# A change to a kernel

A Trainium2 kernel in raw Bass. Each change is traced through the code before it is run; then its result is given, and at the end why.

## The inputs

From the reference program:

~~~python
D_MODEL = 1024
BATCH = 1
SEQ = 512
DEPTH = 1
DEC_BATCH = 1
DEC_SEQ = 256
PAST_LEN = 128
SSM_EXPAND = 2
D_INNER = SSM_EXPAND * D_MODEL
SSM_HEAD_DIM = 64
SSM_HEADS = D_INNER // SSM_HEAD_DIM
SSM_GROUPS = 8
HEADS_PER_GROUP = SSM_HEADS // SSM_GROUPS
D_STATE = 128
CONV_K = 5
CHUNK = 128
CONV_CH = D_INNER + 2 * SSM_GROUPS * D_STATE
DT_MIN = 1e-3
DT_MAX = 1e-1
POOL_WIDTH = D_MODEL
POOL_WINDOWS = (2, 4, 8, 16)
POOL_GROUPS = len(POOL_WINDOWS)
POOL_GROUP_DIM = POOL_WIDTH // POOL_GROUPS
N_EXPERTS = 16
CAPACITY_FACTOR = 2
EXPERT_FF = 2816
EPS = 1e-6
IN_COLS = D_INNER + CONV_CH + 2 * SSM_HEADS + POOL_WIDTH + 2 * D_MODEL
kernel_name = "hybrid_ssd_pool_ec_encoder"
~~~

## The kernel

This version passes the check below. Parts that the changes do not touch are left out, as marked.

~~~python
from contextlib import ExitStack
import concourse.bass as bass
from concourse import mybir
F32 = mybir.dt.float32
F32R = mybir.dt.float32r
I32 = mybir.dt.int32
U32 = mybir.dt.uint32
ALU = mybir.AluOpType
ACT = mybir.ActivationFunctionType
AX_X = mybir.AxisListType.X
P = 128
D = 1024
KD = D // P
SEQS = (512, 256)
T = sum(SEQS)
NT = T // P
NTP = SEQS[0] // P
G = 8
H = 4
# ... lines 20 to 31 left out
LAST = (14, 15, 16, 17, 18, 19, "p3", 20, 21, "p2", 22, "p1", 23, "p0")
# ... lines 33 to 35 left out
E = 16
CAPS = tuple(2 * s // E for s in SEQS)
SLOTS = sum(CAPS)
ROWS = 32 + E
FT = 2816 // P
BLOCKS = (4, 4, 4, 4, 3, 3)
# ... lines 42 to 50 stand in the diff
EPS = 1e-6
ACUM, DT, DTDE, DS, DC = range(5)
LOG_TERMS = 9
DEC = 3
# ... lines 55 to 58 left out
def chunk_col(c):
    return c * P + (4 if c >= NTP else 0)
# ... lines 61 to 66 left out
class Steps:
    def __init__(self, eng, sem, base=0):
        self.eng, self.sem, self.base, self.n = eng, sem, base, 0
    def __call__(self, ins):
        ins.then_inc(self.sem, 1)
        self.n += 1
        self.eng.wait_ge(self.sem, self.base + self.n)
class Alloc:
    def __init__(self, nc, ctx, held=None, cleared=()):
        self.nc, self.ctx, self.held, self.cleared = nc, ctx, held or ctx, list(cleared)
    def sb(self, name, shape, dt=F32):
        return self.ctx.enter_context(self.nc.sbuf_tensor(name, shape, dt))
    def ps(self, name, shape):
        return self.ctx.enter_context(self.nc.psum_tensor(name, shape, F32))
    def sem(self, name):
        return self.cleared.pop() if self.cleared else self.held.enter_context(self.nc.semaphore(name))
    def sems(self, *names):
        return [self.sem(n) for n in names]
def load_part(sp, A, raw, s_raw, c):
    b, part = divmod(c, 3)
    e, i = divmod(b, NB)
    w = BLOCKS[i] * D
# ... lines 89 to 95 stand in the diff
        h_hi, h_lo, edge, pscale, nw, fo, raw, wx_hi, wx_lo = held
        with ExitStack() as scan:
            b = Alloc(nc, scan)
            room = b.sb("room", [P, 4 * 2 * POOL_IN])
# ... lines 100 to 103 left out
            with ExitStack() as first:
                e = Alloc(nc, first)
                x_rows = e.sb("x_rows", [P, NT, D])
# ... lines 107 to 135 left out
        with ExitStack() as proj:
            up_a = Alloc(nc, proj)
            gt = up_a.sb("g_tab", [P, 2, 3, T])
            y_hi, y_lo = [None] * G, [None] * G
            y_hi[G - 1], y_lo[G - 1], y_hi[G - 2] = (up_a.sb(n, [P, 2, T], F32R) for n in ("y_hi7", "y_lo7", "y_hi6"))
            pool_room = up_a.sb("pool_room", [P, 1216])
# ... lines 142 to 151 stand in the diff
        wo_hi_t, wo_lo_t = (a.sb(n, [P, KD - 2, D], F32R) for n in ("wo_hi", "wo_lo"))
        nffn = a.sb("nffn", [P, D])
        a.sb("rest", [P, (4864 - 4 * D - 4 * KD * E - 32 * 5) // 4])
        wo_raw57 = a.sb("wo_raw57", [P, 3, D])
        pblk = a.sb("pblk", [P, NT - NTP, ROWS])
        pt, left = (a.sb(n, [ROWS, SEQS[0]]) for n in ("pt", "left"))
        tops = a.sb("tops", [ROWS, CAPS[0]])
        place = a.sb("place", [ROWS, CAPS[0]], U32)
        picks = a.sb("picks", [ROWS, CAPS[0]])
        sel = a.sb("sel", [P, NT - NTP, P])
# ... lines 162 to 168 stand in the diff
        out_buf = (fo[:], yt[:].rearrange("p i n -> p (i n)"))
        pad = room[:, 0:2 * CONV_IN].rearrange("p (s n) -> p s n", s=2)
        th = room[:, 2 * CONV_IN:2 * CONV_IN + 2 * CONV_OUT].rearrange("p (s n) -> p s n", s=2)
# ... lines 172 to 180 left out
        off_banks = a.ps("off_banks", [P, 1024])
# ... lines 182 to 195 left out
        p_o = pp
        p_t = off_banks
        p_l = ptr_bank
        p_s = pdg_bank
        p_list = off_banks[0:CAPS[0], 512:512 + E]
        p_first = off_banks[:, 0:CAPS[1]]
        m_par, s_ysp, s_wh, s_wl = a.sems("m_par", "s_ysp", "s_wh", "s_wl")
        s_raw = a.sems("s_raw0", "s_raw1")
# ... lines 204 to 221 left out
        s_x, s_xa, s_h2 = (a.sems(f"{n}0", f"{n}1") for n in ("r_x", "r_xa", "r_h2"))
        m_c, m_n, m_pr, m_pr2, s_woh, s_wol, s_wrn, s_init = a.sems(
            "r_c", "r_n", "r_pr", "r_pr2", "r_woh", "r_wol", "r_wrn", "r_init")
        s_o, s_x2, s_sq2, s_rs2, s_h, s_t, s_ht, s_l, s_mx, s_nb, s_e, s_den, s_pr = a.sems(
            "r_o", "r_x2", "r_sq", "r_rs", "r_h", "r_t", "r_ht", "r_l", "r_mx", "r_nb", "r_e", "r_den", "r_prob")
        s_pb, s_pt, s_cp, s_ch, s_picks, s_ia, s_idx, s_sel = a.sems(
# ... lines 228 to 236 left out
        prepared = (*m_x, *m_xT, m_small, m_const, m_ident, m_nmix, s_wdn, s_rb, s_ssq, s_rstd, s_rows, s_hT, s_dt, s_dve, s_act, s_cum, s_cumT, s_copy,
# ... lines 238 to 257 left out
        def last_outputs(x):
            at = LAST.index(x)
# ... lines 260 to 264 left out
        def ssm_weight(n):
            return 8 * G - 2 + len(LAST) + n
# ... lines 267 to 305 left out
        def _(sp):
            def load_xT(k):
                sp.dma_start(hT[:, k], A["xT"][k]).then_inc(m_xT[k], 16)
# ... lines 309 to 311 left out
            for m in range(2):
                sp.dma_start(raw[:, m], A["w_x"][0, m]).then_inc(s_raw[m], 16)
            load_xT(1)
            load_xT(2)
            sp.dma_start(ident[:], A["ident"]).then_inc(m_ident, 16)
# ... lines 317 to 321 left out
            def load(n, src):
                if n >= 2:
                    sp.wait_ge(s_wl, n - 1)
                sp.dma_start(raw[:, n % 2, 0:width(n)], src).then_inc(s_raw[n % 2], 16)
# ... lines 326 to 360 left out
            for k in range(2, 5):
                sp.dma_start(wo_raw[k], A["w_o"][k]).then_inc(s_wo[k], 16)
# ... lines 363 to 365 left out
            for k in range(5, KD):
                sp.dma_start(wo_raw[k], A["w_o"][k]).then_inc(s_wo[k], 16)
            sp.wait_ge(s_ml, KD)
            for t in range(2):
# ... lines 370 to 375 stand in the diff
                    sp.dma_start(probs_of(0, NTP), prob[:, 0:NTP]).then_inc(m_pr, 16)
                sp.wait_ge(s_x2, t + 1)
                sp.dma_start(xa[t * P:(t + 1) * P, :], x2[:, t % 2, :]).then_inc(s_xa[t % 2], 16)
                if t + 2 < NT:
# ... lines 380 to 392 stand in the diff
                if not (is0(gs) and c < DEC):
                    pool.wait_ge(s_y, 6 * gs + (c - DEC + 1))
                elif c == 0:
                    pool.wait_ge(m_acs, 32)
                pool.dma_start(dec[:, c % DEC].rearrange("p d h l -> p (d h) l"),
                               acs[gs * 2 * H:(gs + 1) * 2 * H, c * P:(c + 1) * P].partition_broadcast(P))\
# ... lines 399 to 437 left out
            def load_y(g):
                pool.dma_start(y_lo[g][:].bitcast(F32), ys[g]).then_inc(s_yld[g], 16)
            def load_gates(i):
                if i >= 2:
                    pool.wait_ge(s_ml, i - 1)
                pool.dma_start(gt[:, i % 2], gx[i].rearrange("k p t -> p k t")).then_inc(s_gt[i % 2], 16)
            def load_up(n):
# ... lines 445 to 447 left out
                for lo, hi, at in ((0, SEQS[0], POOL_AT[0]), (SEQS[0], T, POOL_AT[1])):
                    pool.dma_start(up[n % 2][:, :, at:at + hi - lo],
                                   us[2 * q:2 * q + 2, :, lo:hi].rearrange("i p t -> p i t")).then_inc(m_up[n % 2], 16)
# ... lines 451 to 456 left out
            pool.tensor_tensor(wdt[:], wdt[:], nmix[:].unsqueeze(2).to_broadcast([P, KD, NH]), ALU.mult).then_inc(s_wdn, 1)
# ... lines 458 to 503 left out
            pool.tensor_tensor(wr[:], wr[:], nffn_c[:].unsqueeze(2).to_broadcast([P, KD, E]), ALU.mult).then_inc(s_wrn, 1)
            pool.wait_ge(s_proj, summed(2 * KD - 1))
            pool.sem_inc(s_go, 1)
            for sem in prepared:
                pool.sem_clear(sem)
            pool.memset(pblk[:], -1.0).then_inc(s_init, 1)
            pool.memset(sel[:], 0.0).then_inc(s_init, 1)
            for t in range(NT):
                pool.wait_ge(s_sq2, t + 1)
# ... lines 513 to 516 left out
        def _(act):
            def high(n):
                act.wait_ge(s_raw[n % 2], 16 * (n // 2 + 1))
                if before(n):
                    act.wait_ge(s_proj, before(n))
                act.activation(unit(n, 0), raw[:, n % 2, 0:width(n)], ACT.Copy).then_inc(s_wh, 1)
            def fill_out(k):
# ... lines 524 to 526 left out
                if k < 8:
                    act.activation(out_buf[out_slot(n)], pp[k % 2][:, 0:T], ACT.Copy).then_inc(s_fe, 1)
# ... lines 529 to 551 left out
            def pooled_high(n):
                act.wait_ge(s_pool, n + 1)
                act.wait_ge(s_proj, mapped_in(POOL_ORDER[n - 1], 1) if n else projected(G - 1, 5))
                act.activation(pl_hi, pooled[1 - POOL_ORDER[n] % 2], ACT.Copy).then_inc(s_ph, 1)
# ... lines 556 to 583 left out
            def rows(gs, c):
# ... lines 585 to 590 left out
                act.activation(btok[:, c, :], ptr[:, 2, :], ACT.Copy).then_inc(s_xb, 1)
# ... lines 592 to 601 left out
            def square(gs, c):
# ... lines 603 to 607 left out
                act.activation(sqj[:], y[:, c, :], ACT.Square, accum_out=ssq[:, c:c + 1]).then_inc(s_sq, 1)
            def y_out(gy, c):
# ... lines 610 to 614 left out
                if c % YT == YT - 1:
                    act.wait_ge(s_yte, 6 * gy + c + 1)
                    act.dma_start(ys[gy][:, :, (c + 1 - YT) * P:(c + 1) * P], yt[:]).then_inc(s_ysp, 16)
# ... lines 618 to 631 left out
            def merged_high(i):
                act.wait_ge(s_mg, i + 1)
                act.activation(h_hi[:, i, :], gt[:, i % 2, 0, :], ACT.Copy).then_inc(s_mh, 1)
# ... lines 635 to 695 left out
            def last(gs, gy):
# ... lines 697 to 797 left out
                high(ssm_weight(2 * KD))
                high(ssm_weight(2 * KD + 1))
# ... lines 800 to 804 left out
            def wo_high(k):
                act.wait_ge(s_wo[k], 16)
                act.activation(wo_hi[k], wo_raw[k], ACT.Copy).then_inc(s_woh, 1)
            def row_square(t):
# ... lines 809 to 815 stand in the diff
                    act.wait_ge(s_l, t - 1)
                act.activation(hhT[:, t % 2].rearrange("p k n -> p (k n)"), p_t[:], ACT.Copy).then_inc(s_ht, 1)
            def softmax_exp(t):
                act.wait_ge(s_nb, 1 if t < NTP else 2)
                act.activation(prob[:, t, :], p_l[:, t * E:(t + 1) * E], ACT.Exp, bias=mxl[:, t:t + 1],
                               scale=rstd_r[:, t:t + 1], accum_out=den[:, t:t + 1]).then_inc(s_e, 1)
            def sums_out(lo, hi):
                for d, sign in enumerate((1.0, -1.0)):
                    rows_d = slice(d * G * H, (d + 1) * G * H)
                    ins = act.activation(acT[rows_d, lo:hi].rearrange("r c l -> r (c l)"), p_T[rows_d, 0:(hi - lo) * P],
                                         ACT.Copy, scale=sign)
                ins.then_inc(s_copy, 1)
            act.dma_start(nmix[:], A["norm_mix"]).then_inc(m_nmix, 16)
            def first_high(k):
                act.wait_ge(m_xT[k], 16)
                act.activation(h_hi[:, k, :], hT[:, k, :], ACT.Copy, scale=nmix[:, k:k + 1]).then_inc(s_hh, 1)
            def input_square(c):
                act.wait_ge(m_x[c], 16)
                act.activation(x_rows[:, c, :], x_rows[:, c, :], ACT.Square, accum_out=ssq_x[:, c:c + 1]).then_inc(s_ssq, 1)
# ... lines 835 to 845 left out
            for i, (lo, hi) in enumerate(parts):
                act.wait_ge(s_rows, i + 1)
                act.activation(rb[:, lo:hi], p_bc[:, lo:hi], ACT.Copy).then_inc(s_rb, 1)
            for i, (k, lo, hi) in enumerate(shares):
                act.wait_ge(s_hT, i + 1)
                act.activation(h_hi[:, k, lo:hi], hn[:, k, lo:hi], ACT.Copy).then_inc(s_hh, 1)
# ... lines 852 to 905 left out
        def _(pe):
            def channels(g, j, part):
                if part == 0:
# ... lines 909 to 912 left out
                    pe.wait_ge(s_wl, weight(g, j) + 1)
                rows(j, weight(g, j), part)
            def rows(slot, n, part):
# ... lines 916 to 922 left out
            def fill(k, part):
                if part == 0:
# ... lines 925 to 930 left out
                    pe.wait_ge(s_wl, fill_weight(k) + 1)
                rows(k if k < EARLY else EARLY + last_outputs(k), fill_weight(k), part)
            def pool_map(n, i):
                q = POOL_ORDER[n]
                at = last_outputs(f"p{q}") + i
                pe.wait_ge(s_fe, EARLY + at - 1)
                pe.wait_ge(s_wl, pool_weight(q) + 1)
# ... lines 938 to 945 left out
            def gate_rows(g, c):
                j, part = (4, c) if c < NTP else (5, c - NTP)
                if part == 0:
# ... lines 949 to 952 left out
                    pe.wait_ge(s_wl, weight(g, 5) + 1)
# ... lines 954 to 1093 left out
            def scan_out(gs, i):
                pe.wait_ge(*((s_fe, EARLY + OUTPUTS - 1 + i) if i < 2 else (s_ga, i - 1)))
                for half in range(2):
                    n = 2 * i + half
                    pe.wait_ge(s_wl, ssm_weight(n) + 1)
# ... lines 1099 to 1112 left out
            def keep_warm_in_groups(n, rows, to):
                for _ in range(n):
                    for g in range(3):
                        pe.matmul(to[32 * g:32 * (g + 1), 0:384], ident[:, 32 * g:32 * (g + 1)], rows[:, 0:384],
                                  start=True, stop=True)
                    for i in range(3):
                        pe.matmul(to[96:P, i * P:(i + 1) * P], ident[:, 32 * i:32 * (i + 1)], rows[:, 384:512],
                                  start=True, stop=True)
            def rows_out(t, k0, k1):
                if k0 == 0:
                    pe.wait_ge(*((s_ga, KD - 1 + t) if t < 2 else (s_x2, t - 1)))
                for k in range(k0, k1):
                    pe.wait_ge(s_ml, k + 1)
                    pe.wait_ge(*((s_wl, ssm_weight(2 * KD + k) + 1) if k < 2 else (s_wol, k - 1)))
                    for n in range(2):
                        cols = slice(n * 512, (n + 1) * 512)
                        for i, (m, w) in enumerate(three(h_hi, h_lo, wo_hi, wo_lo)):
                            mm = pe.matmul(p_o[t % 2][:, cols], m[:, k, t * P:(t + 1) * P], w[k][:, cols],
                                           start=(k == 0 and i == 0), stop=(k == KD - 1 and i == 2))
                if k1 == KD:
                    mm.then_inc(s_o, 1)
            def route(t):
                pe.wait_ge(s_x2, t + 1)
                if t:
                    pe.wait_ge(s_ht, t)
# ... lines 1138 to 1140 left out
            def logits(t):
                pe.wait_ge(s_wrn, 1)
                pe.wait_ge(s_ht, t + 1)
                for k in range(KD):
                    mm = pe.matmul(p_l[:, t * E:(t + 1) * E], hhT[:, t % 2, k, :], wr[:, k, :],
                                   start=(k == 0), stop=(k == KD - 1))
                mm.then_inc(s_l, 1)
            def residual():
# ... lines 1149 to 1155 left out
                logits(0)
                route(1)
                rows_out(2, 2, 4)
                logits(1)
                rows_out(2, 4, KD)
                rows_out(3, 0, 2)
                route(2)
                rows_out(3, 2, 4)
                logits(2)
                rows_out(3, 4, KD)
                rows_out(4, 0, 2)
# ... lines 1167 to 1199 stand in the diff
                        for sem, count in waits(j):
                            pe.wait_ge(sem, count)
                    for n0, n1 in parts:
                        if lo <= n0 and n1 <= hi:
                            for i, (w, h) in enumerate(three(wx_hi, wx_lo, h_hi, h_lo)):
# ... lines 1205 to 1258 left out
        def _(dve):
            def low(n):
                dve.wait_ge(s_wh, n + 1)
                dve.tensor_tensor(unit(n, 1), raw[:, n % 2, 0:width(n)], unit(n, 0).bitcast(F32), ALU.subtract)\
                   .then_inc(s_wl, 1)
# ... lines 1264 to 1579 left out
            def wo_low(k):
                dve.wait_ge(s_woh, k - 1)
                dve.tensor_tensor(wo_lo[k], wo_raw[k], wo_hi[k].bitcast(F32), ALU.subtract).then_inc(s_wol, 1)
            def add(t):
                dve.wait_ge(s_x[t % 2], 16 * (t // 2 + 1))
                dve.wait_ge(s_o, t + 1)
                if t >= 2:
                    dve.wait_ge(s_xa[t % 2], 16 * (t // 2))
                    dve.wait_ge(s_sq2, t - 1)
                    dve.wait_ge(s_t, t - 1)
                    dve.wait_ge(s_h, t - 1)
                dve.tensor_tensor(x2[:, t % 2, :], p_o[t % 2][:], xin[:, t % 2, :], ALU.add).then_inc(s_x2, 1)
            def norm(t):
                dve.wait_ge(s_rs2, 2 * t + 2)
                dve.wait_ge(s_x2, t + 1)
                if t == 0:
                    dve.wait_ge(m_n, 32)
                if t >= 2:
                    dve.wait_ge(s_h2[t % 2], 16 * (t // 2))
                dve.scalar_tensor_tensor(out=hh[:, t % 2, :], in0=x2[:, t % 2, :], scalar=rstd_r[:, t:t + 1],
                                         in1=nffn[:], op0=ALU.mult, op1=ALU.mult).then_inc(s_h, 1)
            def softmax(part, between=None):
                lo, hi = (0, NTP) if part == 0 else (NTP, NT)
                dve.wait_ge(s_l, hi)
                dve.wait_ge(s_rs2, 2 * hi)
                dve.tensor_reduce(mxl[:, lo:hi], p_l[:, lo * E:hi * E].rearrange("p (t e) -> p t e", t=hi - lo),
                                  AX_X, ALU.max, negate=True).then_inc(s_mx, 1)
                dve.wait_ge(s_mx, part + 1)
                dve.tensor_tensor(mxl[:, lo:hi], mxl[:, lo:hi], rstd_r[:, lo:hi], ALU.mult).then_inc(s_nb, 1)
                if between:
                    between()
                dve.wait_ge(s_e, hi)
                dve.reciprocal(den[:, lo:hi], den[:, lo:hi]).then_inc(s_den, 1)
                dve.wait_ge(s_den, part + 1)
                if part:
                    dve.tensor_tensor(pblk[:, :, 32:ROWS], prob[:, lo:hi, :],
                                      den[:, lo:hi].unsqueeze(2).to_broadcast([P, hi - lo, E]), ALU.mult).then_inc(s_pb, 1)
                dve.tensor_tensor(prob[:, lo:hi, :], prob[:, lo:hi, :],
                                  den[:, lo:hi].unsqueeze(2).to_broadcast([P, hi - lo, E]), ALU.mult).then_inc(s_pr, 1)
            ch = Steps(dve, s_ch)
            def chosen(part):
                return ((slice(0, E), SEQS[0], CAPS[0]), (slice(32, ROWS), SEQS[1], CAPS[1]))[part]
            def values(part):
# ... lines 1623 to 1625 left out
                dve.tensor_copy(pt[r, 0:n], p_s[r, 0:n]).then_inc(s_cp, 1)
                dve.wait_ge(s_cp, part + 1)
            def top(part, i):
                r, n, _ = chosen(part)
                ch(dve.max(tops[r, 8 * i:8 * i + 8], (left if i else pt)[r, 0:n]))
            def found(part, i):
                r, n, _ = chosen(part)
                ch(dve.max_index(place[r, 8 * i:8 * i + 8], tops[r, 8 * i:8 * i + 8], (left if i else pt)[r, 0:n]))
            def dropped(part, i):
                r, n, _ = chosen(part)
                ch(dve.match_replace(left[r, 0:n], tops[r, 8 * i:8 * i + 8], (left if i else pt)[r, 0:n], -2.0))
            def best(part, i):
                top(part, i)
                found(part, i)
                if 8 * (i + 1) < chosen(part)[2]:
                    dropped(part, i)
# ... lines 1642 to 1650 stand in the diff
                add(1)
                norm(0)
                norm(1)
                add(2)
                norm(2)
                add(3)
                norm(3)
# ... lines 1658 to 1676 stand in the diff
                numbered(1)
                for t in range(NT - NTP):
                    dve.wait_ge(s_ia, 2)
                    dve.tensor_scalar(sel[:, t, 0:CAPS[1]], p_first, tok[:, t:t + 1], None, ALU.is_equal).then_inc(s_sel, 1)
                dve.wait_ge(s_ia, 3)
                dve.tensor_copy(idx[CAPS[0]:SLOTS, :], p_s[CAPS[0]:SLOTS, 256:256 + E]).then_inc(s_idx, 1)
# ... lines 1683 to 1777 left out
            dve.wait_ge(m_acs, 32)
            dve.wait_ge(s_head, 1)
            for g in range(1, G):
# ... lines 1781 to 1801 stand in the diff
        ye = a.sb("ye", [SLOTS, D])
        nfin = a.sb("nfin", [P, D])
        xg = a.sb("xg", [SLOTS, D])
        idx_o = a.sb("idx_o", [CAPS[1], 1], I32)
        ssq = a.sb("ssqf", [P, NT + 1])
        rstd = a.sb("rstdf", [P, NT + 1])
        places = [raw[(PARTS - 10 + i) % RAW][:, j * D:(j + 1) * D] for i in range(3) for j in range(4)]
        xf, of = places[0:NT], places[NT:2 * NT]
        gu_banks = a.ps("p_gu", [P, 1024])
        p_gu = [gu_banks[:, i * 512:(i + 1) * 512] for i in range(2)]
        p_h, p_z = (a.ps(n, [P, 512]) for n in ("p_h", "p_z"))
        p_x = a.ps("p_x", [P, 1024])
        p_y = a.ps("p_y", [P, 1024])
        s_raw = [*s_raw, *a.sems(*[f"e_raw{i}" for i in range(EARLY_RAW, RAW)])]
        s_gu, s_tg, s_sg, s_hid, s_hT, s_dn, s_ye, s_free = a.sems(
            "e_gu", "e_tg", "e_sg", "e_hid", "e_hT", "e_dn", "e_ye", "e_free")
        s_ig, s_is, s_g, s_xt, s_xc, s_sc, s_aff = a.sems("e_ig", "e_is", "e_g", "e_xt", "e_xc", "e_sc", "e_aff")
        s_go = a.sem("e_go")
        f_x = a.sems(*[f"f_x{t}" for t in range(NT)])
        f_n, f_io, f_off, f_g, f_y, f_row, f_rsq, f_fin, f_sq, f_rs, f_o, f_out, f_put = a.sems(
            "f_n", "f_io", "f_off", "f_g", "f_y", "f_row", "f_rsq", "f_fin", "f_sq", "f_rs", "f_o", "f_out", "f_put")
# ... lines 1823 to 1831 stand in the diff
            return FT * (b // NB) + sum(BLOCKS[:b % NB])
        def result_at(e):
            return GROUPS * NB * (e + 1)
        def tokens_at(e):
            return GROUPS * NB * (e - 1) + GROUPS * NB // 2
        def quad(q):
            return slice(32 * q, 32 * (q + 1))
# ... lines 1839 to 1841 left out
        y_last = [t[quad(3), 0:2 * P] for t in (p_y[:, 0:512], p_y[:, 512:1024], p_z)]
        LAST_AT = 6 * P
        SQUARES_AT = ROUNDS - 5
        NORMS_AT = ROUNDS - 4
        def listed(engine):
            for sem, count in mixed:
                engine.wait_ge(sem, count)
        @block.sync
        def _(sp):
            def load(c):
# ... lines 1852 to 1864 stand in the diff
                load(c)
            sp.wait_ge(s_gu, ROUNDS - 2 * GROUPS)
            sp.wait_ge(s_dn, tiles_to(NB * E - 3))
            sp.wait_ge(s_sc, 16 * (E - 1))
            for t in range(NT):
                sp.dma_start(xf[t], xa[t * P:(t + 1) * P, :]).then_inc(f_x[t], 16)
            for t in range(NT):
                out, row = (outs[0], t * P) if t < NTP else (outs[1], (t - NTP) * P)
                sp.wait_ge(f_o, t + 1)
                sp.dma_start(out[0, row:row + P, :], of[t]).then_inc(f_out, 16)
            sp.wait_ge(f_out, 16 * NT)
        @block.gpsimd
# ... lines 1877 to 1883 stand in the diff
            def affinity(e):
                pool.wait_ge(*((s_xt, e + 2) if e else (s_g, 32)))
                pool.tensor_copy(aff[:, e:e + 1], xe[:, D + e:D + e + 1]).then_inc(s_aff, 1)
                pool.wait_ge(s_aff, e + 1)
            def scatter(e):
                pool.tensor_copy(idx_s[:], idx[:, e:e + 1]).then_inc(s_is, 1)
# ... lines 1890 to 1892 left out
                pool.indirect_dma_start(xa, bass.IndirectOffsetOnAxis(ap=idx_s[:, 0:1], axis=0), ye[:], None,
                                        compute_op=ALU.add).then_inc(s_sc, 16)
                pool.wait_ge(s_sc, 16 * e + 16)
                pool.sem_inc(s_free, 1)
# ... lines 1897 to 1909 stand in the diff
            for e in range(E - 2):
                affinity(e + 1)
                gather(e + 2)
# ... lines 1913 to 1917 left out
            pool.indirect_dma_start(xg[:], None, xa, bass.IndirectOffsetOnAxis(ap=idx_g[:, 0:1], axis=0)).then_inc(f_g, 16)
# ... lines 1919 to 1937 left out
        def _(act):
            def gated(r):
                act.wait_ge(s_gu, r + 1)
# ... lines 1941 to 1944 left out
            def tokens(e):
                act.wait_ge(s_xt, e + 2)
                act.activation(tiles(xT[:, e % 2, :]), turned, ACT.Copy).then_inc(s_xc, 1)
            def result(e):
# ... lines 1949 to 1951 left out
                for g in range(GROUPS):
                    ins = act.activation(ye[quad(g), LAST_AT:D], y_last[g], ACT.Copy, scale=aff[quad(g), e:e + 1])
                ins.then_inc(s_ye, 1)
# ... lines 1955 to 1963 stand in the diff
                    if r == result_at(e):
                        result(e)
                for e in range(1, E):
# ... lines 1967 to 1972 left out
            act.activation(ye[:], xg[:], ACT.Square, accum_out=ssq[0:SLOTS, NT:NT + 1]).then_inc(f_rsq, 1)
        @block.vector
        def _(dve):
# ... lines 1976 to 1995 left out
            def summed(b):
# ... lines 1997 to 1999 left out
                rows = xg[:, b * 3 * P:(b + 1) * 3 * P]
                ins = dve.scalar_tensor_tensor(out=rows, in0=y_first[b][0:SLOTS, :], scalar=aff[:, E - 1:E], in1=rows,
                                               op0=ALU.mult, op1=ALU.add)
                for g in ((0, 1), (2,))[b]:
                    rows = xg[quad(g), LAST_AT:D]
                    ins = dve.scalar_tensor_tensor(out=rows, in0=y_last[g], scalar=aff[quad(g), E - 1:E], in1=rows,
                                                   op0=ALU.mult, op1=ALU.add)
                ins.then_inc(f_row, 1)
            def norm(t):
                dve.wait_ge(f_rs, 2 * t + 2)
# ... lines 2010 to 2018 stand in the diff
                    if r == result_at(e):
                        result(e)
                if 0 <= r - NORMS_AT < 3:
                    norm(2 * (r - NORMS_AT))
                    norm(2 * (r - NORMS_AT) + 1)
            summed(0)
            summed(1)
            for b in range(2):
                dve.wait_ge(f_rs, 2 * NT + 2)
                cols = slice(b * 512, (b + 1) * 512)
                dve.scalar_tensor_tensor(out=xg[:, cols], in0=xg[:, cols], scalar=rstd[0:SLOTS, NT:NT + 1],
                                         in1=nfin[0:SLOTS, cols], op0=ALU.mult, op1=ALU.mult).then_inc(f_fin, 1)
        @block.tensor
        def _(pe):
            def part(b, i):
                return raw[(3 * b + i) % RAW]
# ... lines 2035 to 2054 stand in the diff
                def hidden(g):
                    return hT[:, (GROUPS * b + g) % (2 * GROUPS), quad(i)]
                for g in range(GROUPS):
                    pe.matmul(y_first[half][quad(g), :], hidden(g), w[:, half * 3 * P:(half + 1) * 3 * P],
                              start=first, stop=last)
                for g in ((0, 1), (2,))[half]:
                    mm = pe.matmul(y_last[g], hidden(g), w[:, LAST_AT:D], start=first, stop=last)
                return mm
            def down(b, tiles):
                if b and b % NB == 0:
                    pe.wait_ge(s_ye, 2 * (b // NB))
                loaded(b, 2)
                pe.wait_ge(s_hT, GROUPS * (b + 1))
                for i in tiles:
                    added(b, i, 0)
                    added(b, i, 1).then_inc(s_dn, 1)
            def tokens(e):
                pe.wait_ge(s_g, 16 * e + 32)
                pe.wait_ge(s_xc, e + 1)
                for k in range(KD):
# ... lines 2075 to 2098 stand in the diff
                        tokens(e)
            b = NB * E - 1
            down(b - 1, range(BLOCKS[(b - 1) % NB]))
            down(b, range(BLOCKS[b % NB] - 1))
            for half in range(2):
                added(b, BLOCKS[b % NB] - 1, half).then_inc(f_y, 1)
def build(nc, A, outs):
    acs = nc.dram_tensor("acs", (G * 2 * H, T), F32).ap()
    ys = nc.dram_tensor("ys", (G, P, 2, T), F32).ap()
    us = nc.dram_tensor("us", (KD, P, T), F32).ap()
    gx = nc.dram_tensor("gx", (KD, 3, P, T), F32).ap()
    h2 = nc.dram_tensor("h2", (T, D + E), F32).ap()
    xa = nc.dram_tensor("xa", (T, D), F32).ap()
    with ExitStack() as signals, ExitStack() as ctx, nc.Block() as block:
        a = Alloc(nc, ctx, signals)
# ... lines 2114 to 2137 stand in the diff
    from concourse import mybir as _mybir
    from concourse.bass_utils import run_bass_kernel_spmd as _run
    w = {k: np.asarray(v) for k, v in inputs.items()}
    x = np.concatenate([w["x_prompt"][0], w["x_sample"][0]])
# ... lines 2142 to 2145 left out
    o_u, o_ga, o_gb = o_dt + NH, o_dt + NH + D, o_dt + NH + 2 * D
# ... lines 2147 to 2155 left out
    def tiles(a, off, n):
        return a[:, off:off + G * n * P].reshape(-1, G, n, P)
# ... lines 2158 to 2178 left out
    arrays = {
# ... lines 2180 to 2185 left out
        "w_x": np.concatenate([np.concatenate([xs, b, c], axis=3).transpose(2, 3, 0, 1, 4).reshape(G, 4, P, -1),
                               z.reshape(P, 2, KD // 2, G, GW).transpose(3, 1, 0, 2, 4).reshape(G, 2, P, -1)],
                              axis=1),
# ... lines 2189 to 2209 left out
    A = {k[3:]: nc.dram_tensor(k, v.shape, _mybir.dt.from_np(v.dtype), kind="ExternalInput").ap()
         for k, v in arrays.items()}
    outs = [nc.dram_tensor(f"out_{i}", (1, s, D), F32, kind="ExternalOutput").ap() for i, s in enumerate(SEQS)]
# ... lines 2213 to 2215 left out
~~~

## The check

Each version is built for the chip and then run in the instruction-level simulator with its race detector on. The run must end, and the outputs must be finite and agree with the reference within bounds. A version can fail by a data race, a semaphore race, a deadlock, NaN or inf, wrong values, a read of memory that it has not written, or a refusal by the build. The simulator fills memory that was never written with NaN and refuses most reads of bytes that still belong to an earlier tile.

## Change 1, to the kernel above

~~~diff
--- before.py
+++ after.py
@@ -42,9 +42,12 @@
 NB = len(BLOCKS)
 PARTS = 3 * NB * E
 EARLY_RAW = 3
-HELD_RAW = 4
+HELD_RAW = 5
+SLOT_ORDER = (4, 9, 0, 1, 2, 3, 8, 5, 7, 6)
 RAW = 10
 CW = max(BLOCKS) * D
+RAW_END = (RAW - 1) * CW
+FIRST_AT = (209760 - 19040 - 4 * (RAW - 1) * CW) // 4
 QUADS = 4
 GROUPS = SLOTS // 32
 ROUNDS = GROUPS * NB * E
@@ -89,7 +92,7 @@
     at = (3 * sum(BLOCKS[:i]) * D + part * w) * P
     src = A["w_e"][e:e + 1, at:at + w * P].rearrange("e (p n) -> p (e n)", p=P)
     sp.dma_start(raw[c % RAW][:, 0:w], src).then_inc(s_raw[c % RAW], 16)
-def mixer(nc, block, signals, A, cst, acs, ys, us, gx, h2, xa, prob, idx, held, e_raw, s_eraw):
+def mixer(nc, block, signals, A, cst, acs, ys, us, gx, h2, xa, prob, idx, idx_p, held, e_raw, s_eraw):
     with ExitStack() as ctx:
         a = Alloc(nc, ctx, signals)
         ident, tri_f, tri_b, ones, neg_half = cst
@@ -142,10 +145,10 @@
             y_lo[G - 2] = up_a.sb("y_lo6", [P, 2, T], F32R)
             for g in range(G - 2):
                 y_hi[g], y_lo[g] = (up_a.sb(f"{n}{g}", [P, 2, T], F32R) for n in ("y_hi", "y_lo"))
+        a.sb("slot_end", [P, 1192])
         rows_t = a.sb("rows", [P, KD * T])
+        a.sb("hole", [P, 856])
         hhT = a.sb("hhT", [P, 2, KD, P])
-        sq = a.sb("sq2", [P, D])
-        wo_raw4 = a.sb("wo_raw4", [P, 1, D])
         wr = a.sb("wr", [P, KD, E])
         nffn_c = a.sb("nffn_c", [P, KD])
         mxl, den, ssq_r, rstd_r = (a.sb(n, [P, NT]) for n in ("mxl", "den", "ssq2", "rstd2"))
@@ -162,7 +165,9 @@
         tok = a.sb("tok", [P, 8])
         a.sb("gap", [P, (12320 - 4 * (NT - NTP) * P - 32) // 4])
         wo_raw23 = a.sb("wo_raw23", [P, 2, D])
-        wo_raw = [None, None, wo_raw23[:, 0], wo_raw23[:, 1], wo_raw4[:, 0], *(wo_raw57[:, i] for i in range(3))]
+        sq = wo_raw57[:, 0]
+        wo_raw = [None, None, wo_raw23[:, 0], wo_raw23[:, 1],
+                  hhT[:, 1].rearrange("p k n -> p (k n)"), *(wo_raw57[:, i] for i in range(3))]
         wo_hi, wo_lo = ([w[:, 0], w[:, 1], *(t[:, k] for k in range(KD - 2))]
                         for w, t in ((wx_hi, wo_hi_t), (wx_lo, wo_lo_t)))
         xin, x2, hh = (rows_t[:, i * 2 * D:(i + 1) * 2 * D].rearrange("p (s n) -> p s n", s=2) for i in range(3))
@@ -370,6 +375,10 @@
                 sp.dma_start(xin[:, t, :], A["x"][t]).then_inc(s_x[t], 16)
             sp.dma_start(tok[:, 0:NT - NTP], A["tok"]).then_inc(m_n, 16)
             sp.dma_start(nffn[:], A["norm_ffn"].partition_broadcast(P)).then_inc(m_n, 16)
+            sp.wait_ge(s_wl, ssm_weight(2 * KD + 1) + 1)
+            load_part(sp, A, e_raw, s_eraw, 0)
+            sp.wait_ge(s_wol, 2)
+            load_part(sp, A, e_raw, s_eraw, 1)
             for t in range(NT):
                 if t == NT - 1:
                     sp.wait_ge(s_pr, 1)
@@ -380,13 +389,15 @@
                     sp.dma_start(xin[:, t % 2, :], A["x"][t + 2]).then_inc(s_x[t % 2], 16)
                 if t == NT - 1:
                     sp.wait_ge(s_o, NT)
-                    load_part(sp, A, e_raw, s_eraw, 0)
-                    load_part(sp, A, e_raw, s_eraw, 1)
+                    load_part(sp, A, e_raw, s_eraw, 2)
+                if t < NTP:
+                    sp.wait_ge(s_h, t + 1)
+                    sp.dma_start(h2[t * P:(t + 1) * P, 0:D], hh[:, t % 2, :]).then_inc(s_h2[t % 2], 16)
+            for t in range(NTP, NT):
                 sp.wait_ge(s_h, t + 1)
                 sp.dma_start(h2[t * P:(t + 1) * P, 0:D], hh[:, t % 2, :]).then_inc(s_h2[t % 2], 16)
             sp.wait_ge(s_pr, 2)
             sp.dma_start(probs_of(NTP, NT), prob[:, NTP:NT]).then_inc(m_pr2, 16)
-            load_part(sp, A, e_raw, s_eraw, 2)
         @block.gpsimd
         def _(pool):
             def load_bc(gs, c):
@@ -809,7 +820,7 @@
                 act.wait_ge(s_x2, t + 1)
                 if t:
                     act.wait_ge(s_sq2, t)
-                act.activation(sq[:], x2[:, t % 2, :], ACT.Square, accum_out=ssq_r[:, t:t + 1]).then_inc(s_sq2, 1)
+                act.activation(sq, x2[:, t % 2, :], ACT.Square, accum_out=ssq_r[:, t:t + 1]).then_inc(s_sq2, 1)
             def row_turned(t):
                 act.wait_ge(s_t, t + 1)
                 if t > 1:
@@ -1167,33 +1178,31 @@
                 route(3)
                 rows_out(4, 2, 4)
                 logits(3)
-                rows_out(4, 4, 7)
+                rows_out(4, 4, 6)
                 pe.wait_ge(s_pr, 1)
                 for b in range(NTP):
                     mm = pe.transpose(p_s[0:E, b * P:(b + 1) * P], prob[:, b, :], ident[:])
                 mm.then_inc(s_pt, 1)
-                rows_out(4, 7, KD)
+                rows_out(4, 6, KD)
                 rows_out(5, 0, 2)
                 route(4)
                 rows_out(5, 2, 4)
                 logits(4)
                 rows_out(5, 4, KD)
+                keep_warm_in_groups(3, x2[:, 0], p_o[0])
                 route(5)
+                keep_warm_in_groups(2, x2[:, 0], p_o[0])
+                pe.wait_ge(s_picks, 1)
+                pe.wait_ge(s_ht, NT)
+                pe.transpose(p_list, picks[0:E, :], ident[0:E, 0:E]).then_inc(s_ia, 1)
                 logits(5)
-                pe.wait_ge(s_picks, 1)
-                pe.transpose(p_list, picks[0:E, :], ident[0:E, 0:E]).then_inc(s_ia, 1)
+                keep_warm_in_groups(6, x2[:, 0], p_o[0])
                 pe.wait_ge(s_cp, 1)
                 pe.wait_ge(s_pb, 1)
                 for b in range(NT - NTP):
                     mm = pe.transpose(p_s[0:ROWS, b * P:(b + 1) * P], pblk[:, b, :], ident[:])
                 mm.then_inc(s_pt, 1)
-                pe.wait_ge(s_h, NT - 1)
-                keep_warm_in_groups(5, hh[:, 0], p_o[0])
-                pe.wait_ge(s_picks, 2)
-                pe.matmul(p_first, ident[32:ROWS, 32:33].to_broadcast([E, P]), picks[32:ROWS, 0:CAPS[1]],
-                          start=True, stop=True).then_inc(s_ia, 1)
-                pe.matmul(p_s[CAPS[0]:SLOTS, 256:256 + E], picks[32:ROWS, 0:CAPS[1]], ident[32:ROWS, 32:ROWS],
-                          start=True, stop=True).then_inc(s_ia, 1)
+                keep_warm_in_groups(2, x2[:, 0], p_o[0])
             def pair(j0, lo, hi, k, waits):
                 for j in (j0, j0 + 1):
                     if k == 0 and lo == 0:
@@ -1642,9 +1651,7 @@
             def numbered(part):
                 r, _, cap = chosen(part)
                 dve.tensor_scalar(picks[r, 0:cap], place[r, 0:cap], float(part * SEQS[0]), None, ALU.add).then_inc(s_picks, 1)
-            def listed_and_normed():
-                dve.wait_ge(s_ia, 1)
-                dve.tensor_copy(idx[0:CAPS[0], :], p_list).then_inc(s_idx, 1)
+            def last_normed():
                 norm(5)
             def residual():
                 add(0)
@@ -1658,19 +1665,23 @@
                 softmax(0)
                 values(0)
                 best(0, 0)
+                top(0, 1)
+                found(0, 1)
                 add(4)
-                best(0, 1)
-                norm(4)
-                for i in range(2, 5):
+                dropped(0, 1)
+                for i in range(2, 6):
                     best(0, i)
-                top(0, 5)
+                top(0, 6)
+                found(0, 6)
                 add(5)
-                found(0, 5)
-                dropped(0, 5)
-                best(0, 6)
+                dropped(0, 6)
                 best(0, 7)
                 numbered(0)
-                softmax(1, listed_and_normed)
+                dve.wait_ge(s_ia, 1)
+                dve.tensor_copy(idx_p[:], p_list[:, 0:1]).then_inc(s_idx, 1)
+                dve.tensor_copy(idx[0:CAPS[0], :], p_list).then_inc(s_idx, 1)
+                norm(4)
+                softmax(1, last_normed)
                 values(1)
                 for i in range(CAPS[1] // 8):
                     best(1, i)
@@ -1781,21 +1792,19 @@
                 both(g, g - 1)
             last(G - 1)
             residual()
-        return (prepared, (*((sem, 16 * NT // 2) for sem in (*s_xa, *s_h2)), (s_idx, 2), (m_pr, 16), (m_pr2, 16)),
-                (*((sem, 16 * NTP // 2) for sem in s_h2), (m_pr, 16), (s_idx, 1)), (hh, sel, s_h, s_sel))
-def experts(nc, block, signals, cleared, mixed, prompted, picked, A, cst, raw, s_raw, h2, xa, idx, outs):
+        return (prepared, (*((sem, 16 * NT // 2) for sem in (*s_xa, *s_h2)), (s_idx, 3), (m_pr, 16), (m_pr2, 16)),
+                (*((sem, 16 * NTP // 2) for sem in s_h2), (m_pr, 16), (s_idx, 1), (s_o, NT)),
+                (hh, sel, picks, p_first, p_s, s_h, s_sel, s_picks, s_ia, s_xa, s_h2))
+def experts(nc, block, signals, cleared, mixed, prompted, picked, A, cst, raw, s_raw, h2, xa, idx, idx_p, outs):
     with ExitStack() as ctx:
         a = Alloc(nc, ctx, signals, cleared)
         ident, neg_half = cst[0], cst[4]
-        more = a.sb("more", [P, RAW - HELD_RAW, CW])
-        raw = [*raw, *(more[:, i] for i in (3, 4, 5, 0, 1, 2))]
-        a.sb("between", [P, 2048])
+        a.sb("slots", [P, RAW_END])
         idx_g = a.sb("idx_g", [SLOTS, 1], I32)
         idx_s = a.sb("idx_s", [SLOTS, 1], I32)
         aff = a.sb("aff", [SLOTS, E])
         xe = a.sb("xe", [SLOTS, D + E])
         xT = a.sb("xT", [P, 2, KD * SLOTS])
-        a.sb("lists", [P, KD * SLOTS * 2])
         tg = a.sb("tg", [P, 2, P])
         hid = a.sb("hid", [P, 2, P])
         hT = a.sb("hidT", [P, 2 * GROUPS, P])
@@ -1823,9 +1832,9 @@
         def tiles(ap):
             return ap.rearrange("p (k s) -> p k s", k=KD)
         turned = p_x[:].rearrange("p (k s) -> p k s", k=KD)[:, :, 0:SLOTS]
-        hh_rows, sel, s_h, s_sel = picked
-        lists = ((0, CAPS[0], p_h[:, 0:KD * CAPS[0]].rearrange("p (k s) -> p k s", k=KD)),
-                 (CAPS[0], SLOTS, gu_banks[:].rearrange("p (k s) -> p k s", k=KD)))
+        hh_rows, sel, picks, p_first, p_s, s_h, s_sel, s_picks, s_ia, s_xa, s_h2 = picked
+        prompt_rows = p_h[:, 0:KD * CAPS[0]].rearrange("p (k s) -> p k s", k=KD)
+        chosen_rows = p_z[:, 0:2 * P]
         def wide(r):
             return 32 * BLOCKS[r // GROUPS % NB]
         def tiles_to(b):
@@ -1852,13 +1861,17 @@
                 b, part = divmod(c - RAW, 3)
                 sp.wait_ge(*((s_gu, GROUPS * (b + 1)) if part < 2 else (s_dn, tiles_to(b + 1))))
                 load_part(sp, A, raw, s_raw, c)
-            load_part(sp, A, raw, s_raw, 3)
-            listed(sp)
-            for c in range(4, 7):
+            sp.wait_ge(s_g, 16)
+            for c in range(3, 7):
                 load_part(sp, A, raw, s_raw, c)
             sp.wait_ge(s_xt, 1)
-            for c in range(7, RAW):
+            for sem in s_xa:
+                sp.wait_ge(sem, 16 * NT // 2)
+            for c in range(7, 9):
                 load_part(sp, A, raw, s_raw, c)
+            sp.wait_ge(s_xt, 2)
+            listed(sp)
+            load_part(sp, A, raw, s_raw, 9)
             sp.dma_start(nfin[:], A["norm_final"].partition_broadcast(P)).then_inc(f_n, 16)
             sp.dma_start(idx_o[:], idx[CAPS[0]:SLOTS, E - 1:E]).then_inc(f_io, 16)
             for c in range(RAW, PARTS):
@@ -1877,7 +1890,7 @@
         def _(pool):
             def gather(e):
                 pool.tensor_copy(idx_g[:], idx[:, e:e + 1]).then_inc(s_ig, 1)
-                pool.wait_ge(s_ig, e + 2)
+                pool.wait_ge(s_ig, e + 1)
                 pool.sem_inc(s_go, 1)
                 pool.indirect_dma_start(xe[:], None, h2, bass.IndirectOffsetOnAxis(ap=idx_g[:, 0:1], axis=0))\
                     .then_inc(s_g, 16)
@@ -1897,13 +1910,11 @@
             for sem, count in prompted:
                 pool.wait_ge(sem, count)
             pool.sem_inc(s_free, 1)
-            pool.tensor_copy(idx_g[0:CAPS[0], :], idx[0:CAPS[0], 0:1]).then_inc(s_ig, 1)
-            pool.wait_ge(s_ig, 1)
             pool.sem_inc(s_go, 1)
             pool.indirect_dma_start(xe[0:CAPS[0], :], None, h2[0:SEQS[0], :],
-                                    bass.IndirectOffsetOnAxis(ap=idx_g[0:CAPS[0], 0:1], axis=0)).then_inc(s_g, 16)
+                                    bass.IndirectOffsetOnAxis(ap=idx_p[:, 0:1], axis=0)).then_inc(s_g, 16)
             listed(pool)
-            pool.wait_ge(s_xt, 2)
+            pool.wait_ge(s_xt, 1)
             gather(0)
             affinity(0)
             gather(1)
@@ -1955,9 +1966,8 @@
             def square(t):
                 act.wait_ge(f_x[t], 16)
                 act.activation(of[t], xf[t], ACT.Square, accum_out=ssq[:, t:t + 1]).then_inc(f_sq, 1)
-            lo, hi, at = lists[1]
             act.wait_ge(s_xt, 1)
-            act.activation(tiles(xT[:, 0, :])[:, :, lo:hi], at[:, :, 0:hi - lo], ACT.Copy).then_inc(s_xc, 1)
+            act.activation(tiles(xT[:, 0, :])[:, :, 0:CAPS[0]], prompt_rows, ACT.Copy).then_inc(s_xc, 1)
             for r in range(ROUNDS):
                 gated(r)
                 for e in range(E - 1):
@@ -2010,9 +2020,9 @@
                 dve.wait_ge(f_n, 16)
                 dve.scalar_tensor_tensor(out=of[t], in0=xf[t], scalar=rstd[:, t:t + 1], in1=nfin[:],
                                          op0=ALU.mult, op1=ALU.mult).then_inc(f_o, 1)
-            lo, hi, at = lists[0]
             dve.wait_ge(s_xt, 2)
-            dve.tensor_copy(tiles(xT[:, 0, :])[:, :, lo:hi], at).then_inc(s_xc, 1)
+            dve.transpose(tiles(xT[:, 0, :])[:, :, CAPS[0]:SLOTS], chosen_rows.rearrange("p (k s) -> p k s", k=KD))\
+                .then_inc(s_xc, 1)
             for r in range(ROUNDS):
                 gated(r)
                 for e in range(E - 1):
@@ -2035,20 +2045,23 @@
             def loaded(b, i):
                 c = 3 * b + i
                 pe.wait_ge(s_raw[c % RAW], 16 * (c // RAW + 1))
-            def gate_up(b, g):
+            def gate_up(b, g, k0=0, k1=KD):
                 r, e, w = GROUPS * b + g, b // NB, 2 * wide(GROUPS * b)
                 if r >= 2:
                     pe.wait_ge(s_hid, r - 1)
-                if g == 0 and b % NB == 0:
+                if r == 0:
+                    pe.wait_ge(s_xc, 1)
+                if g == (0 if e else 2) and b % NB == 0:
                     pe.wait_ge(s_xc, e + 2)
-                for k in range(KD):
+                for k in range(k0, k1):
                     if g == 0 and k % (KD // 2) == 0:
                         loaded(b, k // (KD // 2))
                     for q in range(QUADS):
                         at = (k % (KD // 2) * QUADS + q) * w
                         mm = pe.matmul(p_gu[r % 2][quad(q), 0:w], xT[:, e % 2, k * SLOTS + 32 * g:k * SLOTS + 32 * (g + 1)],
                                        part(b, k // (KD // 2))[:, at:at + w], start=(k == 0), stop=(k == KD - 1))
-                mm.then_inc(s_gu, 1)
+                if k1 == KD:
+                    mm.then_inc(s_gu, 1)
             def added(b, i, half):
                 first, last = (b % NB == 0 and i == 0), (b % NB == NB - 1 and i == BLOCKS[b % NB] - 1)
                 w = part(b, 2)[:, i * D:(i + 1) * D]
@@ -2075,24 +2088,37 @@
                     mm = pe.transpose(turned[:, k, :], xe[:, k * P:(k + 1) * P],
                                       ident[0:SLOTS, 0:SLOTS])
                 mm.then_inc(s_xt, 1)
+            def sample_lists():
+                pe.wait_ge(s_picks, 2)
+                pe.matmul(p_first, ident[32:ROWS, 32:33].to_broadcast([E, P]), picks[32:ROWS, 0:CAPS[1]],
+                          start=True, stop=True).then_inc(s_ia, 1)
+                pe.matmul(p_s[CAPS[0]:SLOTS, 256:256 + E], picks[32:ROWS, 0:CAPS[1]], ident[32:ROWS, 32:ROWS],
+                          start=True, stop=True).then_inc(s_ia, 1)
             def chosen():
-                for k in range(KD):
-                    for t in range(NT - NTP):
-                        mm = pe.matmul(lists[1][2][:, k, :], hh_rows[:, t, k * P:(k + 1) * P], sel[:, t, :],
+                pe.wait_ge(s_h, NT)
+                pe.wait_ge(s_sel, NT - NTP)
+                for t in range(NT - NTP):
+                    rows = hh_rows[:, t, :].rearrange("p (k q s) -> p k q s", q=QUADS, s=32)
+                    for q in range(QUADS):
+                        mm = pe.matmul(chosen_rows[quad(q), :], sel[:, t, 0:CAPS[1]], rows[:, :, q, :],
                                        start=(t == 0), stop=(t == NT - NTP - 1))
-                return mm
-            pe.wait_ge(s_h, NT)
-            pe.wait_ge(s_sel, NT - NTP)
-            chosen().then_inc(s_xt, 1)
+                mm.then_inc(s_xt, 1)
             pe.wait_ge(s_g, 16)
             for k in range(KD):
-                mm = pe.transpose(lists[0][2][:, k, :], xe[0:CAPS[0], k * P:(k + 1) * P], ident[0:CAPS[0], 0:CAPS[0]])
+                mm = pe.transpose(prompt_rows[:, k, :], xe[0:CAPS[0], k * P:(k + 1) * P], ident[0:CAPS[0], 0:CAPS[0]])
             mm.then_inc(s_xt, 1)
+            gate_up(0, 0)
+            gate_up(0, 1, 0, KD // 2)
+            sample_lists()
+            gate_up(0, 1, KD // 2, KD)
+            chosen()
             for b in range(NB * E):
-                gate_up(b, 0)
+                if b:
+                    gate_up(b, 0)
                 if b and b < NB * E - 1:
                     down(b - 1, range(BLOCKS[(b - 1) % NB]))
-                gate_up(b, 1)
+                if b:
+                    gate_up(b, 1)
                 gate_up(b, 2)
                 for e in range(1, E):
                     if GROUPS * b + 3 == tokens_at(e):
@@ -2114,24 +2140,30 @@
         cst = [a.sb(n, [P, P]) for n in ("ident", "tri_f", "tri_b", "ones")] + [a.sb("neg_half", [P, NT])]
         idx = a.sb("idx", [SLOTS, E], I32)
         prob = a.sb("prob", [P, NT, E])
+        idx_p = a.sb("idx_p", [CAPS[0], 1], I32)
         with ExitStack() as early:
             f = Alloc(nc, early)
             h_hi, h_lo = (f.sb(n, [P, KD, T], F32R) for n in ("h_hi", "h_lo"))
+            wx_hi, wx_lo = (f.sb(n, [P, 2, KD * P], F32R) for n in ("wx_hi", "wx_lo"))
             edge = f.sb("edge", [P, NQ, WINDOWS[-1]])
             pscale = f.sb("pscale", [P, KD])
             nw = f.sb("nw", [P, 2 * G])
             fo = f.sb("fo", [P, T])
             w_raw = f.sb("w_raw", [P, 2, KD * P])
-            wx_hi, wx_lo = (f.sb(n, [P, 2, KD * P], F32R) for n in ("wx_hi", "wx_lo"))
             held = (h_hi, h_lo, edge, pscale, nw, fo, w_raw, wx_hi, wx_lo)
             held_size = 4 * (2 * KD * T + NQ * WINDOWS[-1] + KD + 2 * G + T + 6 * KD * P)
-        raw_t = a.sb("raw", [P, HELD_RAW, CW])
-        raw = [raw_t[:, i] for i in range(HELD_RAW)]
+        with ExitStack() as slots:
+            f = Alloc(nc, slots)
+            raw_t = f.sb("raw", [P, RAW - 1, CW])
+            f.sb("to_first", [P, FIRST_AT])
+            first_t = f.sb("raw_first", [P, CW])
+            at = [*(raw_t[:, i] for i in range(RAW - 1)), first_t[:]]
+            raw = [at[i] for i in SLOT_ORDER]
         s_raw = a.sems(*[f"e_raw{i}" for i in range(EARLY_RAW)])
         with ExitStack() as behind:
-            Alloc(nc, behind).sb("behind", [P, held_size // 4 - HELD_RAW * CW])
-            cleared, mixed, prompted, picked = mixer(nc, block, signals, A, cst, acs, ys, us, gx, h2, xa, prob, idx, held, raw, s_raw)
-        experts(nc, block, signals, cleared, mixed, prompted, picked, A, cst, raw, s_raw, h2, xa, idx, outs)
+            Alloc(nc, behind).sb("behind", [P, held_size // 4])
+            cleared, mixed, prompted, picked = mixer(nc, block, signals, A, cst, acs, ys, us, gx, h2, xa, prob, idx, idx_p, held, raw, s_raw)
+        experts(nc, block, signals, cleared, mixed, prompted, picked, A, cst, raw, s_raw, h2, xa, idx, idx_p, outs)
 def kernel(**inputs):
     import numpy as np
     import concourse.bacc as _bacc
~~~

### Trace

1. The diff in order.
- Constants: `SLOT_ORDER` and `FIRST_AT` redefine where the ten weight slots lie.
- Mixer tiles: `slot_end` and `hole` are added, `sq2` and `wo_raw4` removed. `sq` becomes `wo_raw57[:, 0]`, and `wo_raw[4]` becomes `hhT[:, 1]`.
- Mixer sync queue: parts 0 and 1 load before the row loop, part 2 after `s_o` = 6. Stores of h2 rows 4 and 5 move behind the loop.
- Mixer PE: the `p_list` transpose precedes `logits(5)`, the warmers read `x2[:, 0]`, and the sample lists move to experts.
- Mixer DVE: order of `add`, `norm(4)` and `best` changes; `idx_p` is new; `s_idx` totals 3.
- Returned tuples: `prompted` gains `(s_o, NT)`.
- Experts: tile offsets; `prompt_rows` in `p_h`, `chosen_rows` in `p_z`; part waits; `s_ig` count; a DVE transpose; split `gate_up`.
- Build: `idx_p`, reordered held tiles, slots overlaid on the mixer.

2. Byte map, relative to the end of the constants. `h_hi` and `h_lo` are 0..49152, `wx_hi`/`wx_lo` 49152..65536. With `NQ` = 4, the small tiles and `w_raw` reach 77152. `slot_end` (4768) ends at 81920 = 5 × 16384. `rows_t` is 81920..106496: `xin` to 90112, `x2` to 98304, `hh` to 106496. `hole` ends at 109920, `hhT` at 118112, `wr` and five 32-byte pieces at 118784, `wo_hi` at 143360, `wo_lo` at 167936, `nffn` at 172032, `rest` at 172128, `wo_raw57` at 184416. `pblk`, `pt`, `left`, `tops`, `place`, `picks` reach 189664, `sel` 190688, `tok` 190720. `FIRST_AT` = 43264/4 puts `raw_first` at 147456 + 43264 = 190720, exactly behind `tok`. `wo_raw23` is 201984..210176. The exact boundaries support the assumption that no unseen tile lies between.

3. Space. Constants are 2048 + 32 + 64 + 384 + 32 = 2560 bytes, counting small tiles as 32. The end is 2560 + 210176 = 212736, against about 208 KiB. Old pieces 24576 + 8192 + 4096 + 4096 = 40960; new 4768 + 24576 + 3424 + 8192 = 40960. The mixer tiles behind `hhT`, and so the end, move by only the 32 bytes of `idx_p`. The total of the scan phase cannot be formed.

4. Is `hhT[:, 1]` free when `wo_raw[4]` is in it? Its address, 114016, equals that of the removed `wo_raw4`. `row_turned(1)` writes it after `route(1)`, which needs `s_x2`, hence `s_o`, hence `rows_out(0)` through k = 7 with `s_wol` = 6. Both splitters are done. The same chain frees `wo_raw57[:, 0]` for `sq`, since `row_square(0)` waits `s_x2`.

5. Part 0 goes to `at[4]`, 65536..81920: small held tiles, `w_raw`, and the start of the earlier `gt`. The queue has passed `s_ml` = 8, and now waits for the last `s_wl`, so the low split of the last raw weight is over and ACT's high copy precedes it. Part 1 goes to `at[9]`, 190720..207104, crossing `wo_raw23`. `s_wol` = 2 counts `wo_low(2)` and `wo_low(3)`, exactly those two tiles. Can this wait block the queue? The loads `range(2, 5)` and `range(5, KD)` are already issued ahead of it; no row store is needed by the splits.

6. Part 2 goes to `at[0]`, in `h_hi`, after `s_o` = 6. Parts 3 to 6 go to `at[1]`, `at[2]`, `at[3]`, `at[8]`, after `s_g` = 16. That gather was issued after Pool waited `(s_o, NT)`. These slots hold h, wx and wo tiles, whose last reader is `rows_out(5)`.

7. Part 7 covers `xin` and `x2`. Are `norm(5)` and the warmers finished? `s_xt` = 1 is raised by PE behind the warmers and behind `s_pb`; `norm(5)` is ahead of the pblk multiply on DVE, a strict FIFO by the Trainium skill "PSUM — Partial Sum Buffer". `s_xa` = 48 on both closes the stores. Part 8, 114688..131072, covers `den` at about 118688, read by the last prob multiply after `s_pb`. `s_xt` does not cover that read, but the same sync queue executed `sp.wait_ge(s_pr, 2)` first. Closed by that line.

8. Part 9 covers `hh`. `s_xt` = 2 comes from `chosen()`, and `listed(sp)` waits `s_h2` = 48 each. `nfin` (167104..171200) overlaps `nffn`; `chosen()` waited `s_h` = 6. `xe` (147584..151744) and `xT`, `tg`, `hid`, `hT` lie in `wo_lo` and are written after the gather's `s_o` wait. Experts end near 175400, below `picks`, `sel` and `tok`.

9. DVE order. `best(0, 0)`; top, found, add(4), dropped for 1; 2 to 5; top, found, add(5), dropped for 6; 7. All eight maxima groups are found once. `add(4)` needs `s_h` = 3, `add(5)` `s_h` = 4, both earlier. `norm(4)` waits `s_h2[0]` = 32, so store 4 cannot fill Pool's count of 32. PE's `s_pr` wait needs `softmax(0)`, fed by `logits(3)`; no cycle.

10. `p_list` lies in the same bank as half of `p_t`. PE waits `s_ht` = 6 before writing it, so ACT has read `route(5)`. DVE then waits `s_ia` = 1 and raises `s_idx` for `idx_p` first. The prompted wait of 1 matches, and the mixed wait of 3 counts all copies. The prompt gather is confined to h2 rows 0..511, so stores of rows 512 and up do not overlap.

11. Counts in experts. `s_xt`: prompt 1, chosen 2, then tokens(1) = 3 = e + 2. `s_xc`: ACT 1 after `s_xt` 1, DVE 2 after `s_xt` 2. `gate_up(0, 0)` waits 1, and only ACT can give it because PE has not yet issued chosen. Groups 0 and 1 read slots 0..63; group 2 waits 2. For expert 1, group 0 waits 3. `s_ig` now starts with gather(0), so e + 1 is right. Pool waits `s_xt` = 1 before overwriting `xe`.

12. Could PE and DVE block each other? DVE needs `s_ia` 2 and 3, raised in `sample_lists()` after `s_picks` = 2; PE has only rounds 0 and 1 ahead, with no `s_hid` wait. Then chosen needs `s_sel` = 2, which DVE gives before waiting `s_xt` = 2. `gate_up(0, 2)` needs `s_hid` = 1, after DVE's transpose. It proceeds.

13. Values of chosen. For q, partition 32q + c and column 32k + s hold the row of slot c, feature 128k + 32q + s. Transposing each 32×32 block gives partition 32q + s, slot c in k: exactly the xT layout at slots 64..95. The four q accumulate in different quadrants of one bank, so their `start` flags do not clear one another. The Trainium skill "VectorE: DVE Perf Modes" confirms 32×32 blocks but lists SBUF as the destination and does not state this fp32 PSUM pattern; VectorE may read PSUM. The builder's acceptance is a remaining risk.

14. PSUM overlays. `down(0)` first writes `p_z` and `p_y` after `gate_up(0, 2)` waited `s_xc` = 2 and after `s_sel`, so their reads of chosen and `p_first` are over. `turned` waits `s_g` = 48, behind `s_idx` = 3. If `pp` is the first four banks, `p_gu` and `p_h` do not meet `p_first` or `p_s`; the allocation lines are left out. Clears: PE and sync start on reused semaphores after results of Pool's `s_rs2` loop, behind the clears.

15. Nothing traced fails. The riskiest new access is part 8 over `den`, closed by `sp.wait_ge(s_pr, 2)` on its own queue. Residual risks are the unseen PSUM order and the legality of the DVE transpose. The forecast is a pass.

Verdict before the run: it passes the check (chance of passing: 79 in 100).

### Result

The version passed the check. It also gave the right result on a Trainium2 chip.

## Why change 1 passed

A near version failed with a data race:

~~~text
PsumBankConflict: PSUM bank conflict (core 0): PE WRITE(off_banks) and the earlier Activation READ(off_banks) both use PSUM bank 7, partitions 0-31, and nothing orders them: the earlier instruction is Activation instruction #835 and engine PE is only synchronized with Activation instructions through #833.
Prior Instruction I-2778 : ACT Activation wait:S[r_l]>=4 out=[dt.float32@hhT_set+1024:[[2048, 128], [1, 1024]]] in=[dt.float32@off_banks_set:[[1024, 128], [1, 1024]], 0, 1, 0] func=ActivationFunctionType.Copy  update:S[r_ht]++1
[cut]
~~~

From that version to this one:

~~~diff
--- before.py
+++ after.py
@@ -1194,4 +1194,5 @@
                 keep_warm_in_groups(2, x2[:, 0], p_o[0])
                 pe.wait_ge(s_picks, 1)
+                pe.wait_ge(s_ht, NT)
                 pe.transpose(p_list, picks[0:E, :], ident[0:E, 0:E]).then_inc(s_ia, 1)
                 logits(5)
~~~

The weak place is the transpose into `p_list`, which now comes before `logits(5)`. `p_list` is `off_banks[0:CAPS[0], 512:512 + E]`, in the second bank of `off_banks`. `row_turned` reads that same bank when it copies all of `p_t` into `hhT`.

Before the change, `logits(5)` stood in front of the transpose. Its `pe.wait_ge(s_ht, t + 1)`, a count of 6, covered ACT's last read. With the order swapped, the remaining PE waits reach only `s_ht` = 5, and `s_picks` = 1 follows only earlier ACT work, such as the `s_e` counts in `softmax(0)`, not this read. The added `pe.wait_ge(s_ht, NT)` restores the count of 6.

The near version lacks only that line. Its message names PE's write and ACT's read of `off_banks` in bank 7, partitions 0-31. I-2778 waits `S[r_l]>=4` and writes `hhT_set+1024`, which fits `row_turned(5)`: `s_l` at t - 1 = 4, and slot 5 % 2 = 1. PE being synchronized only through #833 likely means `row_turned(4)`.

The deciding rule is in the message and in the Trainium skill's PSUM page: PE and ACT must not access one bank and quadrant at once, even at other addresses.

The trace in hindsight. The forecast was right. Step 10 decided it: "PE waits `s_ht` = 6 before writing it, so ACT has read `route(5)`", which is what the near version lacks. Step 2 rested on left-out sizes (`NQ` = 4) and on no unseen tile. Step 14 guessed the PSUM order, which the message's bank 7 supports, and leaned on the unprinted increment of `s_rs2` for the clears. The simulator pass settles the builder's acceptance of the DVE transpose out of PSUM, left open in step 13. The right result on the chip supports its values there.

To carry over. When a PE write is moved ahead of a block, list the waits inside that block and check that the moved write still waits for ACT's last read of the PSUM bank it writes.
